# A change to a kernel

A Trainium2 kernel in Tile. Each change is traced through the code before it is run; then its result is given, and at the end why.

## The inputs

From the reference program:

~~~python
D_MODEL = 2048
BATCH = 1
SEQ = 256
DEPTH = 2
N_META = 16
EPS = 1e-6
NEG = -1e30
ATT_BLOCK = 128
SWA_HEADS = 16
SWA_KV_HEADS = 4
SWA_HEAD_DIM = 64
SWA_WINDOW = 128
MLA_HEADS = 16
MLA_Q_RANK = 512
MLA_KV_RANK = 256
MLA_NOPE_DIM = 64
MLA_ROPE_DIM = 32
MLA_V_DIM = 64
ROPE_THETA = 10000.0
REC_EXPAND = 128
REC_HEADS = D_MODEL // REC_EXPAND
REC_VDIM = D_MODEL // REC_HEADS
REC_CHUNK = 64
D_FF = 5632
CONV_WIDTH = 3
N_ATT_LAYERS = (DEPTH + 1) // 2
N_REC_LAYERS = DEPTH // 2
SWA_Q = SWA_HEADS * SWA_HEAD_DIM
SWA_KV = SWA_KV_HEADS * SWA_HEAD_DIM
ATT_IN = SWA_Q + 2 * SWA_KV + MLA_Q_RANK + MLA_KV_RANK + MLA_ROPE_DIM
ATT_OUT = SWA_Q + MLA_HEADS * MLA_V_DIM
REC_K = REC_HEADS * REC_EXPAND
REC_V = REC_HEADS * REC_VDIM
REC_IN = 2 * REC_K + 2 * REC_V
kernel_name = 'hybrid_swa_mla_hgrn2_convffn_meta'
_drawn_inputs = setup_inputs
def setup_inputs(seed: int = 0) -> dict:
    key = jax.random.key(seed)
    ks = jax.random.split(key, 24)
    f32 = jnp.float32
    def w(k, shape, fan_in):
        return jax.random.normal(k, shape, f32) * (fan_in ** -0.5)
    def gain(k, shape):
        return 1.0 + 0.02 * jax.random.normal(k, shape, f32)
    NA, NR = N_ATT_LAYERS, N_REC_LAYERS
    return {
        'x': jax.random.normal(ks[0], (BATCH, SEQ, D_MODEL), f32),
        'meta_tokens': jax.random.normal(ks[1], (N_META, D_MODEL), f32),
        'mix_norm': gain(ks[2], (DEPTH, D_MODEL)),
        'ffn_norm': gain(ks[3], (DEPTH, D_MODEL)),
        'final_norm': gain(ks[4], (D_MODEL,)),
        'att_w_in': w(ks[5], (NA, D_MODEL, ATT_IN), D_MODEL),
        'att_sinks': 0.5 * jax.random.normal(ks[6], (NA, SWA_HEADS), f32),
        'mla_q_norm': gain(ks[7], (NA, MLA_Q_RANK)),
        'mla_w_uq': w(ks[8], (NA, MLA_Q_RANK, MLA_HEADS * (MLA_NOPE_DIM + MLA_ROPE_DIM)), MLA_Q_RANK),
        'mla_kv_norm': gain(ks[9], (NA, MLA_KV_RANK)),
        'mla_w_ukv': w(ks[10], (NA, MLA_KV_RANK, MLA_HEADS * (MLA_NOPE_DIM + MLA_V_DIM)), MLA_KV_RANK),
        'att_w_out': w(ks[11], (NA, ATT_OUT, D_MODEL), ATT_OUT),
        'rec_w_in': w(ks[12], (NR, D_MODEL, REC_IN), D_MODEL),
        'rec_lower_bounds': jax.random.normal(ks[13], (NR, REC_K), f32),
        'rec_out_norm': gain(ks[14], (NR, REC_VDIM)),
        'rec_w_out': w(ks[15], (NR, REC_V, D_MODEL), REC_V),
        'ffn_w_up': w(ks[16], (DEPTH, D_MODEL, D_FF), D_MODEL),
        'ffn_w_gate': w(ks[17], (DEPTH, D_MODEL, D_FF), D_MODEL),
        'ffn_conv_w': w(ks[18], (DEPTH, CONV_WIDTH, D_FF), CONV_WIDTH),
        'ffn_conv_b': 0.01 * jax.random.normal(ks[19], (DEPTH, D_FF), f32),
        'ffn_w_down': w(ks[20], (DEPTH, D_FF, D_MODEL), D_FF),
    }
def setup_inputs(seed=0):
    import zlib
    import numpy as np
    out = dict(_drawn_inputs(seed))
    spreads = {}
    factors = {'mix_norm': 3.524,
     'final_norm': 8.204,
     'att_sinks': 64.0,
     'mla_q_norm': 8.0,
     'mla_kv_norm': 8.0,
     'rec_out_norm': 18.172,
     'ffn_conv_b': 39.971,
     'ffn_norm': 8.0}
    for name, (base, spread) in spreads.items():
        noise = np.random.default_rng([zlib.crc32(name.encode()), seed]).standard_normal(out[name].shape)
        drawn = base * np.exp(spread * noise) if base else spread * noise
        out[name] = jnp.asarray(drawn.astype(out[name].dtype))
    for name, factor in factors.items():
        out[name] = (out[name] * factor).astype(out[name].dtype)
    return out
~~~

## The kernel

This version passes the check below. Parts that the changes do not touch are left out, as marked.

~~~python
from contextlib import ExitStack
from itertools import chain
import concourse.bass as bass
import concourse.tile as tile
from concourse import mybir
from concourse._compat import with_exitstack
F = mybir.dt.float32
R = mybir.dt.float32r
U8 = mybir.dt.uint8
AF = mybir.ActivationFunctionType
OP = mybir.AluOpType
PSUM = bass.MemoryType.PSUM
P = 128
D = 2048
NK = D // P
NM = 16
T = 272
# ... lines 18 to 20 left out
KP = 4
CW = 256
@with_exitstack
def trunk_kernel(ctx, tc, x, meta_tokens, mix_norm, ffn_norm, final_norm, att_w_in, att_sinks,
# ... lines 25 to 27 left out
    V, S, G, PE = nc.vector, nc.scalar, nc.gpsimd, nc.tensor
    const = ctx.enter_context(tc.tile_pool(name="const", bufs=1))
    raws = ctx.enter_context(tc.tile_pool(name="raws", bufs=3))
    his = ctx.enter_context(tc.tile_pool(name="his", bufs=4))
    los = ctx.enter_context(tc.tile_pool(name="los", bufs=4))
    nrm = ctx.enter_context(tc.tile_pool(name="nrm", bufs=1))
    psm = ctx.enter_context(tc.tile_pool(name="psm", bufs=4, space=PSUM))
    psa = ctx.enter_context(tc.tile_pool(name="psa", bufs=1, space=PSUM))
    def exp_ln_tables(after=None):
# ... lines 37 to 41 left out
    ctx.enter_context(tc.manual_schedule(engines={mybir.EngineType.PE}))
    ident = const.tile([P, P], F, name="ident")
    G.memset(ident, 0.0)
    G.affine_select(ident, ident, pattern=[[-1, P]], compare_op=OP.not_equal, fill=1.0, base=0,
                    channel_multiplier=1)
    ones = const.tile([P, P], F, name="ones")
    G.memset(ones, 1.0)
    epsc = const.tile([P, 1], F, name="epsc")
    G.memset(epsc, EPS)
    hs = const.tile([P, NK, T], F, name="hs")
    xs = const.tile([P, NK, 2, T], R, name="xs")
    xh, xl = xs[:, :, 0, :], xs[:, :, 1, :]
    gains = const.tile([P, 71], F, name="gains")
    MIX, QN, KVN, RON, FFN = 0, 32, 36, 38, 39
    convs = const.tile([P, 2, 4, 44], F, name="convs")
    later = []
    def load_vectors(pool, rows, n, at_once=False):
        base = rows[0][1]
        g_n = pool.tile([n, P], F, name=f"g_n{base}")
        for src, r, k in rows:
            later.append(lambda src=src, r=r, k=k: nc.sync.dma_start(g_n[r - base:r - base + k, :], src))
            if at_once:
                later.pop()()
        def turn():
            pg = psm.tile([P, n], F, name="mm")
            PE.transpose(pg, g_n, ident[:n, :n])
            V.tensor_copy(gains[:, base:base + n], pg)
        return turn
    def load_convs(pool):
        c_n = pool.tile([88, 2, 2, P], F, name="c_n")
        later.extend([
            lambda: nc.sync.dma_start(c_n[:, :, 0], ffn_conv_w[:, 0:2].rearrange("l w (k p) -> (w k) l p", p=P)),
            lambda: nc.sync.dma_start(c_n[:44, :, 1], ffn_conv_w[:, 2].rearrange("l (k p) -> k l p", p=P)),
            lambda: nc.sync.dma_start(c_n[44:, :, 1], ffn_conv_b.rearrange("l (k p) -> k l p", p=P))])
        def turn():
            pc = psm.tile([P, 4, 88], F, name="mm")
            for i in range(4):
                PE.transpose(pc[:, i], c_n[:, i // 2, i % 2], ident[:88, :88])
            V.tensor_copy(convs.rearrange("p l w k -> p (l w k)"), pc.rearrange("p i k -> p (i k)"))
        return turn
    def spread(steps):
        for _ in steps:
            if later:
                later.pop(0)()
            yield
    turns_of = [0, 0]
    def fetch(w, k0, nk, c0, ncols=CW):
        raw = raws.tile([P, nk, ncols], F, name="raw")
        nc.sync.dma_start(raw, w[k0 * P:(k0 + nk) * P, c0:c0 + ncols].rearrange("(k p) c -> p k c", p=P))
        return raw
    def split(raw):
        hi = his.tile(list(raw.shape), R, name="hi")
        lo = los.tile(list(raw.shape), R, name="lo")
        S.copy(hi, raw)
        V.tensor_sub(lo, raw, hi.bitcast(F))
        return hi, lo
    def piece(w, k0, nk, c0, ncols=CW):
        return split(fetch(w, k0, nk, c0, ncols))
    def mm3(ps, wh, wl, mh, ml, start, stop):
# ... lines 101 to 111 stand in the diff
                    hi, lo = ws[o // per]
                    cs = slice((o % per) * P, (o % per + 1) * P)
                    mm3(p[:, :n], hi[:, k, cs], lo[:, k, cs], mh, ml, a + k == 0, a + k == nk - 1)
                yield
    def banks(n=2):
        return [psm.tile([P, T], F, name="mm") for _ in range(n)]
    def project(w, c0, k0, nk, mov, n):
        ps = banks()
        for _ in stream(ps, w, c0, k0, nk, mov, n):
            pass
        return ps
    def weave(main, filler):
        for n in main:
            for _ in range(n):
                next(filler, None)
    def drain(gen):
        for _ in gen:
            pass
    def movx(t0):
        return lambda k: (xh[:, k, t0:T], xl[:, k, t0:T])
    acc = nrm.tile([P, T], F, name="acc")
    def prep_hi(i, gcol, t0=0):
        S.activation(xh[:, i, t0:], hs[:, i, t0:], AF.Copy, scale=gains[:, gcol + i:gcol + i + 1])
    def prep_lo(i, gcol, t0=0):
        g = gains[:, gcol + i:gcol + i + 1]
        V.scalar_tensor_tensor(xl[:, i, t0:], hs[:, i, t0:], g, xh[:, i, t0:].bitcast(F), op0=OP.mult,
                               op1=OP.subtract)
    def prep(i, gcol, t0=0, adder=V):
        prep_hi(i, gcol, t0)
        prep_lo(i, gcol, t0)
        squares(hs[:, i, t0:], i == 0, t0, None, adder)
    def squares(src, first, t0=0, a=None, adder=V):
        a = acc if a is None else a
        n = src.shape[-1]
        if first:
            S.activation(a[:, t0:t0 + n], src, AF.Square)
            return
        sq = nrm.tile([P, T], F, name="sq", bufs=2)
        S.activation(sq[:, :n], src, AF.Square)
        adder.tensor_add(a[:, t0:t0 + n], a[:, t0:t0 + n], sq[:, :n])
    def rstd_of(dim, t0=0, a=None, name="rstd"):
        a = acc if a is None else a
        n = T - t0
        ps = psa.tile([P, T], F, name="s", bufs=2)
        PE.matmul(ps[:, :n], ones, a[:, t0:], start=True, stop=True)
        v = nrm.tile([P, T], F, name="nv")
        V.tensor_scalar(v[:, :n], ps[:, :n], 1.0 / dim, EPS, op0=OP.mult, op1=OP.add)
        y = nrm.tile([P, T], F, name=name)
        S.activation(y[:, t0:], v[:, :n], AF.Ln)
        S.activation(y[:, t0:], y[:, t0:], AF.Exp, scale=-0.5)
        w = nrm.tile([P, T], F, name="nw")
        V.tensor_mul(w[:, :n], y[:, t0:], y[:, t0:])
        V.tensor_mul(w[:, :n], w[:, :n], v[:, :n])
# ... lines 165 to 231 stand in the diff
            G.memset(m_swa, 0.0)
            for c in (0, 2):
                G.affine_select(m_swa[:, c], m_swa[:, c], pattern=[[-1, P]], compare_op=OP.is_ge, fill=NEG,
                                base=0, channel_multiplier=1)
            G.affine_select(m_swa[:, 1], m_swa[:, 1], pattern=[[1, P]], compare_op=OP.is_gt, fill=NEG,
                            base=0, channel_multiplier=-1)
            m_q2 = at.tile([P, 2, P], F, name="m_q2")
            G.memset(m_q2, 0.0)
            G.affine_select(m_q2[:, 1], m_q2[:, 1], pattern=[[-1, P]], compare_op=OP.is_ge, fill=NEG,
                            base=0, channel_multiplier=1)
            m_m3 = at.tile([P, T], F, name="m_m3")
            m_s3 = at.tile([P, 144], F, name="m_s3")
            def last_masks():
                keys, rel, tok = [at.tile([P, 384], F, name="sc", bufs=3) for _ in range(3)]
                G.iota(tok[:, :P].rearrange("p (a b) -> p a b", b=32), pattern=[[0, 4], [1, 32]], base=240,
                       channel_multiplier=0, allow_small_or_imprecise_dtypes=True)
                tokc = at.tile([P, 2], F, name="mx", bufs=4)[:, 0:1]
                V.scalar_tensor_tensor(tok[:, P:2 * P], ident, 1.0, tok[:, :P], op0=OP.mult, op1=OP.mult,
                                       accum_out=tokc)
                G.iota(keys[:, :T], pattern=[[1, T]], base=0, channel_multiplier=0,
                       allow_small_or_imprecise_dtypes=True)
                V.tensor_scalar(rel[:, :T], keys[:, :T], tokc, None, op0=OP.subtract)
                V.tensor_scalar(m_m3, rel[:, :T], 0.0, NEG, op0=OP.is_gt, op1=OP.mult)
                V.tensor_scalar(m_s3, rel[:, P:T], -127.0, NEG, op0=OP.is_lt, op1=OP.mult)
                V.tensor_add(m_s3, m_s3, m_m3[:, P:])
            sink = at.tile([P, 16], F, name="sink")
            nsink = at.tile([P, 16], F, name="nsink")
            sink3 = at.tile([P, 4], F, name="sink3")
            nsink3 = at.tile([P, 4], F, name="nsink3")
            oh = at.tile([P, 8, T], R, name="oh")
            ol = at.tile([P, 8, T], R, name="ol")
            qh = at.tile([P, 4, T], R, name="qh")
            ql = at.tile([P, 4, T], R, name="ql")
            ckv = at.tile([P, 2, T], F, name="ckv")
            kvh = at.tile([P, 2, 384], R, name="kvh")
            kvl = at.tile([P, 2, 384], R, name="kvl")
            cs = at.tile([P, 2, T], F, name="cs")
            swap = [(i + 16) % 32 for i in range(32)]
            kr = at.tile([P, 2, T], F, name="kr")
            qacc = at.tile([P, T], F, name="qacc")
# ... lines 272 to 277 stand in the diff
                    sc = at.tile([P, 384], F, name="sc", bufs=3)
                mx = at.tile([P, 2], F, name="mx", bufs=4)
                parts = [(0, n1), (n1, n)] if n2 else [(0, n1)]
                c = len(parts)
                for q, (a, b) in enumerate(parts):
                    m = mask[q] if isinstance(mask, tuple) else mask[:, a:b]
                    V.tensor_tensor_reduce(sc[:, a:b], ps[:, a:b], m, scale=1.0, scalar=-3e38,
                                           op0=OP.add, op1=OP.max, accum_out=mx[:, q:q + 1])
                nm = at.tile([P, 2], F, name="nm", bufs=4)
                if nsnk is not None:
                    V.tensor_scalar(nm[:, :c], mx[:, :c], -scale, nsnk, op0=OP.mult, op1=OP.min)
                else:
                    V.tensor_scalar(nm[:, :c], mx[:, :c], -scale, None, op0=OP.mult)
                sm = at.tile([P, 2], F, name="sm", bufs=4)
                for q, (a, b) in enumerate(parts):
                    S.activation(sc[:, a:b], sc[:, a:b], AF.Exp, scale=scale, bias=nm[:, q:q + 1],
                                 accum_out=sm[:, q:q + 1])
                if snk is not None:
                    es = at.tile([P, 2], F, name="es", bufs=4)
                    S.activation(es[:, :c], nm[:, :c], AF.Exp, bias=snk)
                    V.tensor_add(sm[:, :c], sm[:, :c], es[:, :c])
                ri = at.tile([P, 2], F, name="ri", bufs=4)
                V.reciprocal(ri[:, :c], sm[:, :c])
                for q, (a, b) in enumerate(parts):
                    V.tensor_scalar(sc[:, a:b], sc[:, a:b], ri[:, q:q + 1], None, op0=OP.mult)
                return sc
            def out_split(ps, h_ap, l_ap):
                S.copy(h_ap, ps)
                V.tensor_sub(l_ap, ps, h_ap.bitcast(F))
            def halves_out(po, h0, val, pieces):
                for c, (a, b, prob) in enumerate(pieces):
                    for pp in range(2):
                        PE.matmul(po[64 * pp:64 * pp + 64, a:b], val(c, h0 + pp), prob(h0 + pp), start=(c == 0),
                                  stop=(c == len(pieces) - 1), skip_group_check=True)
            def out_part(k0, nk, xs, g):
                ps = banks()
                yield from stream(ps, w_out, g * CW, k0, nk, xs, T)
                for o in range(2):
                    V.tensor_add(hs[:, 2 * g + o, :], hs[:, 2 * g + o, :], ps[o])
            halves = [out_part(0, 8, lambda k: (oh[:, k, :], ol[:, k, :]), g) for g in range(8)]
            quarters = [out_part(8, 4, lambda k: (xh[:, 8 + k, :], xl[:, 8 + k, :]), g) for g in range(8)]
            with tc.tile_pool(name="swa", bufs=1, reuse_waits="tile") as sw:
                ks = sw.tile([P, 2, 4, T], R, name="ks")
                vz = sw.tile([P, 3, 4, 64], F, name="vz")
                p3 = [sw.tile([P, 256], F, name=f"p3_{i}") for i in range(2)]
                for i in range(2):
                    G.memset(p3[i], 0.0)
# ... lines 325 to 345 stand in the diff
                scale = 64.0 ** -0.5
                qas = {}
                cqs = []
# ... lines 349 to 377 stand in the diff
                        yield
                def swa(j):
                    qa = qas[j]
                    pt_s = at.tile([P, 4, 416], F, name="pt_s", bufs=2)
                    p3t = sw.tile([P, 4, 16], F, name="p3t", bufs=2)
                    es = {}
                    def product(ps, q, j, a, b):
                        PE.matmul(ps, q, ks[:, 0, j, a:b], start=True, stop=False)
                        PE.matmul(ps, q, ks[:, 1, j, a:b], start=False, stop=True)
                    def scores(i):
                        h = 4 * j + i
                        ss = psa.tile([P, 384], F, name="s", bufs=2)
                        product(ss[:, :P], qa[:, i, :P], j, 0, P)
                        product(ss[:, P:], qa[:, i, P:256], j, 0, 256)
                        es[i] = softmax(ss, P, 256, m_swa.rearrange("p a b -> p (a b)"), scale,
                                        sink[:, h:h + 1], nsink[:, h:h + 1])
                    yield 3 if j else 6
                    s3 = psa.tile([P, 144], F, name="s", bufs=2)
                    product(s3, lasts[j].rearrange("p h t -> p (h t)"), j, P, T)
                    e3 = softmax(s3, 144, 0, m_s3, scale, sink3[:, j:j + 1], nsink3[:, j:j + 1], p3[j % 2])
                    scores(0)
                    yield 4
                    for i in range(4):
                        if i < 3:
                            scores(i + 1)
                            yield 2
                        if i == 0:
                            t3 = psa.tile([P, 2, P], F, name="t", bufs=2)
                            for k in range(2):
                                PE.transpose(t3[:, k, :], e3[:, k * P:(k + 1) * P], ident)
                            t3v = t3.rearrange("q k (h t) -> q k h t", t=32)[:, :, :, 16:]
                            S.copy(pt_s[:, :, 400:], t3v[:, 0])
                            S.copy(p3t, t3v[:, 1])
                        tt = psa.tile([P, 384], F, name="t", bufs=2)
                        for k in range(3):
                            PE.transpose(tt[:, k * P:(k + 1) * P], es[i][:, k * P:(k + 1) * P], ident)
                        S.copy(pt_s[:, i, 0:256], tt[:, 0:256])
                        V.tensor_copy(pt_s[:, i, 272:400], tt[:, 256:384])
                        yield 3
# ... lines 417 to 423 left out
                def latent_q(g):
                    ps = banks()
                    yield from stream(ps, w_in, 1536 + g * CW, 0, NK, movx(0), T)
                    for o in range(2):
                        cq = at.tile([P, T], F, name="cq", bufs=2) if g else ckv[:, o, :]
                        cqs.append(cq)
                        V.tensor_mul(cq, ps[o], rs)
                        squares(cq, g + o == 0, 0, qacc)
                def latent_q_norm():
                    rq = rstd_of(512, 0, qacc, "rq")
                    for c, cq in enumerate(cqs):
                        V.scalar_tensor_tensor(cq, cq, gains[:, QN + c:QN + c + 1], rq, op0=OP.mult, op1=OP.mult)
                        S.copy(qh[:, c, :], cq)
                        V.tensor_sub(ql[:, c, :], cq, qh[:, c, :].bitcast(F))
                def latent_kv():
                    ps = banks()
                    for n, _ in enumerate(stream(ps, w_in, 2048, 0, NK, movx(0), T)):
                        if n == 3:
                            latent_q_norm()
                        yield
                    for o in range(2):
                        V.tensor_mul(ckv[:, o, :], ps[o], rs)
                        squares(ckv[:, o, :], o == 0, 0, kvacc)
                def latent_kv_norm():
                    rkv = rstd_of(256, 0, kvacc, "rkv")
                    for o in range(2):
                        V.scalar_tensor_tensor(ckv[:, o, :], ckv[:, o, :], gains[:, KVN + o:KVN + o + 1],
                                               rkv, op0=OP.mult, op1=OP.mult)
                        S.copy(kvh[:, o, :T], ckv[:, o, :])
                        V.tensor_sub(kvl[:, o, :T], ckv[:, o, :], kvh[:, o, :T].bitcast(F))
                def rotary():
                    pr = psm.tile([P, T], F, name="mm")
                    for a in range(0, NK, 8):
                        raw = raws.tile([P, 8, 32], F, name="raw")
                        nc.sync.dma_start(raw, w_in[a * P:(a + 8) * P, 2304:2336].rearrange("(k p) c -> p k c", p=P))
                        wr = his.tile([P, 8, P], R, name="hi")
                        G.memset(wr[:, :, 64:].bitcast(F), 0.0)
                        S.copy(wr[:, :, 0:32], raw)
                        V.tensor_sub(wr[:, :, 32:64], raw, wr[:, :, 0:32].bitcast(F))
                        for k in range(8):
                            for n, m in enumerate((xh, xl)):
                                PE.matmul(pr, wr[:, k, :], m[:, a + k, :], start=(a + k + n == 0),
                                          stop=(a + k == NK - 1 and n == 1))
                            if k % 2:
                                yield
                        if a == 0:
                            latent_kv_norm()
                    S.copy(kr[0:32, 0, :], pr[32:64])
                    V.tensor_add(kr[0:32, 0, :], kr[0:32, 0, :], pr[0:32])
                    V.tensor_mul(kr[0:32, 0, :], kr[0:32, 0, :], rs[0:32])
                    V.stream_shuffle(kr[0:32, 1, :], kr[0:32, 0, :], swap)
# ... lines 475 to 489 stand in the diff
                    weave(swa(j), filler)
                for _ in filler:
                    next(halves[0], None)
            with tc.tile_pool(name="mla", bufs=1, reuse_waits="tile") as ml:
                p3 = [ml.tile([P, 384], F, name="mp3")] * 2
                km = [ml.tile([P, 4, T], F, name=f"km{i}") for i in range(2)]
                vz = [ml.tile([P, 3, 4, 64], F, name=f"mvz_{i}") for i in range(2)]
                for i in range(2):
                    G.memset(p3[i], 0.0)
                    S.copy(km[i][64:96], kr[0:32, 0:1, :].to_broadcast([32, 4, T]))
                scale = 96.0 ** -0.5
                qms = {}
                def heads(g):
                    b = g % 2
                    qms[g] = qm = ml.tile([P, 4, T], F, name="qm", bufs=2)
                    ps = banks(3 if g else 2)
                    if not g:
                        ps.append(psa.tile([P, T], F, name="t", bufs=2))
                    for a in range(0, 4, 2):
# ... lines 509 to 511 left out
                        hi = his.tile([P, 2, 384], R, name="hi")
                        lo = los.tile([P, 2, 384], R, name="lo")
                        rv = raw.rearrange("p k (h c) -> p k h c", c=96)
                        for d0, n in ((0, 64), (64, 32)):
                            d = slice(4 * d0, 4 * (d0 + n))
                            hv = hi[:, :, d].rearrange("p k (h c) -> p k h c", c=n)
                            S.copy(hv, rv[:, :, :, d0:d0 + n])
                            V.tensor_sub(lo[:, :, d].rearrange("p k (h c) -> p k h c", c=n), rv[:, :, :, d0:d0 + n],
                                         hv.bitcast(F))
                        for k in range(2):
                            for o in range(3):
                                d = slice(o * P, (o + 1) * P)
                                mm3(ps[o], hi[:, k, d], lo[:, k, d], qh[:, a + k, :], ql[:, a + k, :],
                                    a + k == 0, a + k == 3)
                            yield
                    for i in range(4):
                        a = slice(64 * (i % 2), 64 * (i % 2) + 64)
                        S.copy(qm[0:64, i, :], ps[i // 2][a])
# ... lines 530 to 532 left out
                    V.tensor_mul(t1, ps[2], cs[:, 0, :])
                    V.tensor_mul(t2, t2, cs[:, 1, :])
                    V.tensor_add(t1, t1, t2)
                    for i in range(4):
                        S.copy(qm[64:96, i, :], t1[32 * i:32 * i + 32])
                    raw = raws.tile([P, 2, 512], F, name="raw")
                    nc.sync.dma_start(raw, w_ukv[:, 512 * g:512 * (g + 1)].rearrange("(k p) c -> p k c", p=P))
                    hi = his.tile([P, 2, 2, 256], R, name="hi")
                    lo = los.tile([P, 2, 2, 256], R, name="lo")
                    rv = raw.rearrange("p k (h s d) -> p k s h d", s=2, d=64)
                    for s in range(2):
                        S.copy(hi[:, :, s, :].rearrange("p k (h d) -> p k h d", d=64), rv[:, :, s])
                        V.tensor_sub(lo[:, :, s, :].rearrange("p k (h d) -> p k h d", d=64), rv[:, :, s],
                                     hi[:, :, s, :].rearrange("p k (h d) -> p k h d", d=64).bitcast(F))
                    ps = banks()
                    for o in range(2):
                        for k in range(2):
                            mm3(ps[o], hi[:, k, 0, o * P:(o + 1) * P], lo[:, k, 0, o * P:(o + 1) * P],
# ... lines 551 to 610 left out
                drain(halves[0])
                for g, more in enumerate((halves[1:3], halves[3:5], halves[5:8], quarters)):
                    filler = chain(heads(g + 1) if g < 3 else (), *more)
                    weave(mla(g), filler)
                    drain(filler)
# ... lines 616 to 625 left out
    def ffn(l, t_a, t_u, t_x):
        na, nu = T - t_a, T - t_u
        rs = None
        lead = 2 if t_a == 0 else 0
        with tc.tile_pool(name=f"ffn{l}", bufs=2) as fp:
            for f0, nf in ((0, 12), (12, 12), (24, 12), (36, 8)):
                hh = fp.tile([P, 12, T], R, name="hh", bufs=1)
                hl = fp.tile([P, 12, T], R, name="hl", bufs=1)
                for f in range(0, nf, 2):
                    c0 = (f0 + f) * P
                    pa = project(ffn_w_gate[l], c0, 0, NK, movx(t_a), na)
                    if rs is None:
                        rs = rstd_of(D, t_x)
# ... lines 639 to 683 left out
    def recurrence():
# ... lines 685 to 687 left out
        w_in, w_out = rec_w_in[0], rec_w_out[0]
# ... lines 689 to 693 left out
        with tc.tile_pool(name="rec", bufs=1) as rp:
# ... lines 695 to 721 left out
            rs = [None]
# ... lines 723 to 740 left out
            def heads(pr):
                c0 = pr * CW
# ... lines 743 to 781 left out
                for n, _ in enumerate(stream(ps, w_in, 6144 + c0, 0, NK, movx(t_o), no)):
                    if n == 11:
                        for k0, k1 in ((0, 3), (3, 5)):
                            pt = psa.tile([P, 3, P], F, name="t", bufs=2)
# ... lines 786 to 911 left out
            drain(heads(0))
            for pr in range(8):
                filler = heads(pr + 1) if pr < 7 else chain(*[out_half(0, g) for g in range(8)])
                weave(mix(pr), filler)
                drain(filler)
            for g in range(8):
                drain(out_half(8, g))
    rows = {}
    unturned = []
    def turn_some():
        for c in unturned[:2]:
            pt = psa.tile([P, 2, P], F, name="t", bufs=2)
# ... lines 924 to 927 left out
    def up_both(c0):
        ps = [psm.tile([P, 512], F, name="mm") for _ in range(2)]
        for a in range(0, NK, KP):
            hi, lo = piece(ffn_w_up[1], a, KP, c0)
            for k in range(KP):
                for o in range(2):
                    cs = slice(o * P, (o + 1) * P)
# ... lines 935 to 939 left out
    def down_rows(g, f0, nf, hh, hl):
        on, gain = rows["on"], rows["gain"]
        cs = slice(512 * g, 512 * (g + 1))
        ps = [psm.tile([P, 512], F, name="mm") for _ in range(2)]
        final = f0 + nf == 44
        if not (final and g == 3):
            for a in range(0, nf, 2):
                hi, lo = piece(ffn_w_down[1], f0 + a, 2, 512 * g, 512)
# ... lines 948 to 952 left out
        else:
            ws = [piece(ffn_w_down[1], f0 + a, 2, 512 * g, 512) for a in range(0, nf, 2)]
        for b in range(2):
            if final and g == 3:
                t = slice(b * P, (b + 1) * P)
                for k in range(nf):
                    hi, lo = [w[:, k % 2, :] for w in ws[k // 2]]
# ... lines 960 to 968 left out
    def last_norm(b):
# ... lines 970 to 974 left out
        S.activation(r, r, AF.Exp, scale=-0.5)
# ... lines 976 to 979 left out
        for g in range(4):
            cs = slice(512 * g, 512 * (g + 1))
# ... lines 982 to 996 left out
    nc.sync.dma_start(gain, bass.AP(tensor=final_norm.tensor, offset=final_norm.offset, ap=[[0, P], [1, D]]))
# ... lines 998 to 1028 left out
~~~

## The check

Each version is built for the chip and then run in the instruction-level simulator with its race detector on. The run must end, and the outputs must be finite and agree with the reference within bounds. A version can fail by a data race, a semaphore race, a deadlock, NaN or inf, wrong values, a read of memory that it has not written, or a refusal by the build. The simulator fills memory that was never written with NaN and refuses most reads of bytes that still belong to an earlier tile. Tile gives a tile its slot at its first write; tiles of one tag take their slots in the order in which the code first writes them, while other ready work may be reordered; a deadlock over slots is found when the kernel is built.

## Change 1, to the kernel above

~~~diff
--- before.py
+++ after.py
@@ -101,11 +101,16 @@
         PE.matmul(ps, wh, mh, start=start, stop=False)
         PE.matmul(ps, wh, ml, start=False, stop=False)
         PE.matmul(ps, wl, mh, start=False, stop=stop)
-    def stream(ps, w, c0, k0, nk, mov, n):
+    def stream(ps, w, c0, k0, nk, mov, n, ahead=False):
         per = CW // P
+        def pieces(a):
+            return [piece(w, k0 + a, min(KP, nk - a), c0 + c * CW) for c in range(len(ps) // per)]
+        after = pieces(0) if ahead else None
         for a in range(0, nk, KP):
             b = min(KP, nk - a)
-            ws = [piece(w, k0 + a, b, c0 + c * CW) for c in range(len(ps) // per)]
+            ws = after if ahead else pieces(a)
+            if ahead and a + KP < nk:
+                after = pieces(a + KP)
             for k in range(b):
                 mh, ml = mov(a + k)
                 for o, p in enumerate(ps):
@@ -165,67 +170,8 @@
         V.tensor_scalar(w[:, :n], w[:, :n], -0.5, 1.5, op0=OP.mult, op1=OP.add)
         V.tensor_mul(y[:, t0:], y[:, t0:], w[:, :n])
         return y
-    with tc.tile_pool(name="start", bufs=1) as st:
-        m_n = st.tile([NM, D], F, name="m_n")
-        x_n = st.tile([P, 2, D], F, name="x_n")
-        def load(c):
-            cs = slice(c * 512, (c + 1) * 512)
-            for b in range(2):
-                nc.sync.dma_start(x_n[:, b, cs], x[0, b * P:(b + 1) * P, cs])
-        turn_mix = load_vectors(st, [(mix_norm.rearrange("l (k p) -> (l k) p", p=P), MIX, 32)], 32, True)
-        nc.scalar.dma_start(m_n, meta_tokens)
-        ps_kv = banks(4)
-        cuts = [0, 1, 2, *range(4, NK, 2)]
-        parts = {}
-        def fetch_kv(k):
-            n = min([c for c in cuts if c > k] + [NK]) - k
-            parts[k] = fetch(att_w_in[0], k, n, 1024, 512)
-        halves = {}
-        def highs(k):
-            halves[k] = his.tile(list(parts[k].shape), R, name="hi")
-            S.copy(halves[k], parts[k])
-        def lows(k):
-            lo = los.tile(list(parts[k].shape), R, name="lo")
-            V.tensor_sub(lo, parts[k], halves[k].bitcast(F))
-            parts[k] = halves[k], lo
-        def multiply(k):
-            k0 = max(c for c in cuts if c <= k)
-            hi, lo = parts[k0]
-            for o, p in enumerate(ps_kv):
-                cs = slice(o * P, (o + 1) * P)
-                mm3(p, hi[:, k - k0, cs], lo[:, k - k0, cs], xh[:, k, :], xl[:, k, :], k == 0, k == NK - 1)
-        load(0)
-        for k in cuts[:3]:
-            fetch_kv(k)
-        load(1)
-        E = mybir.EngineType
-        with tc.manual_schedule(engines={E.PE, E.DVE, E.Activation}):
-            turn_mix()
-            for i in range(NK + 3):
-                if i < NK:
-                    cs = slice(i * P, (i + 1) * P)
-                    ps = psa.tile([P, T], F, name="t", bufs=2)
-                    PE.transpose(ps[:, 0:NM], m_n[:, cs], ident[:NM, :NM])
-                    PE.transpose(ps[:, NM:NM + P], x_n[:, 0, cs], ident)
-                    PE.transpose(ps[:, NM + P:], x_n[:, 1, cs], ident)
-                    V.tensor_copy(hs[:, i, :], ps)
-                    prep_hi(i, MIX)
-                if 0 < i <= NK:
-                    prep_lo(i - 1, MIX)
-                    squares(hs[:, i - 1, :], i == 1, 0, None, G)
-                if i - 1 in halves:
-                    lows(i - 1)
-                if i in parts:
-                    highs(i)
-                    more = [c for c in cuts if c not in parts]
-                    if more:
-                        fetch_kv(more[0])
-                if i in (3, 7):
-                    load(i // 4 + 2)
-                if i >= 3:
-                    multiply(i - 3)
     def attention():
-        rs = rstd_of(D)
+        rs = None
         w_in, w_uq, w_ukv, w_out = att_w_in[0], mla_w_uq[0], mla_w_ukv[0], att_w_out[0]
         with tc.tile_pool(name="att", bufs=1, reuse_waits="tile") as at:
             m_swa = at.tile([P, 3, P], F, name="m_swa")
@@ -272,6 +218,102 @@
             kvacc = at.tile([P, T], F, name="kvacc")
             G.memset(kvh[:, :, T:].bitcast(F), 0.0)
             G.memset(kvl[:, :, T:].bitcast(F), 0.0)
+            later.extend([
+                lambda: nc.sync.dma_start(sink, bass.AP(tensor=att_sinks.tensor, offset=att_sinks.offset,
+                                                        ap=[[0, P], [1, 16]])),
+                *[lambda r=r: nc.sync.dma_start(sink3[32 * r:32 * (r + 1), :],
+                                                bass.AP(tensor=att_sinks.tensor, offset=att_sinks.offset + r,
+                                                        ap=[[0, 32], [4, 4]])) for r in range(4)],
+                lambda: nc.sync.dma_start(cs, rope.rearrange("i p t -> p i t"))])
+            turn_norms = load_vectors(at, [(mla_q_norm.rearrange("l (k p) -> (l k) p", p=P), QN, 4),
+                                           (mla_kv_norm.rearrange("l (k p) -> (l k) p", p=P), KVN, 2),
+                                           (rec_out_norm, RON, 1)], 7)
+            turns = [load_vectors(at, [(ffn_norm.rearrange("l (k p) -> (l k) p", p=P), FFN, 32)], 32),
+                     load_convs(at)]
+            ps_kv = banks(4)
+            E = mybir.EngineType
+            by_hand = {E.PE, E.DVE, E.Activation}
+            with tc.tile_pool(name="start", bufs=1) as st:
+                m_n = st.tile([P, 2, P], F, name="m_n")
+                x_n = st.tile([P, 2, D], F, name="x_n")
+                def load(c0, n):
+                    nc.sync.dma_start(x_n[:, :, c0:c0 + n], x[0, :, c0:c0 + n].rearrange("(b p) c -> p b c", b=2))
+                def idle():
+                    ps = psa.tile([P, P], F, name="s", bufs=2)
+                    PE.matmul(ps, ones, ones, start=True, stop=True)
+                turn_mix = load_vectors(st, [(mix_norm.rearrange("l (k p) -> (l k) p", p=P), MIX, 32)], 32, True)
+                nc.scalar.dma_start(m_n, meta_tokens.rearrange("(j t) (k p) -> (t k) j p", j=2, p=P))
+                cuts = [0, 1, 2, *range(4, NK, 2)]
+                parts, split_ = {}, {}
+                def fetch_kv(k):
+                    n = min([c for c in cuts if c > k] + [NK]) - k
+                    parts[k] = fetch(w_in, k, n, 1024, 512)
+                def highs(k):
+                    if k not in parts:
+                        return
+                    split_[k] = his.tile(list(parts[k].shape), R, name="hi")
+                    S.copy(split_[k], parts[k])
+                def lows(k):
+                    if k not in split_:
+                        return
+                    lo = los.tile(list(parts[k].shape), R, name="lo")
+                    V.tensor_sub(lo, parts[k], split_[k].bitcast(F))
+                    parts[k] = split_.pop(k), lo
+                    rest = [c for c in cuts if c not in parts]
+                    if rest:
+                        fetch_kv(rest[0])
+                def multiply(k):
+                    k0 = max(c for c in cuts if c <= k)
+                    hi, lo = parts[k0]
+                    for o, p in enumerate(ps_kv):
+                        cols = slice(o * P, (o + 1) * P)
+                        mm3(p, hi[:, k - k0, cols], lo[:, k - k0, cols], xh[:, k, :], xl[:, k, :], k == 0, k == NK - 1)
+                load(0, 256)
+                fetch_kv(0)
+                load(256, 256)
+                fetch_kv(1)
+                fetch_kv(2)
+                load(512, 512)
+                with tc.manual_schedule(engines=by_hand):
+                    for _ in range(4):
+                        idle()
+                    turn_mix()
+                    for j in range(2):
+                        ps = psa.tile([P, 8, NK], F, name="t", bufs=2)
+                        PE.transpose(ps.rearrange("p t k -> p (t k)"), m_n[:, j, :], ident)
+                        V.tensor_copy(hs[:, :, 8 * j:8 * j + 8], ps.rearrange("p t k -> p k t"))
+                    for i in range(NK + 2):
+                        if i < NK:
+                            cols = slice(i * P, (i + 1) * P)
+                            ps = psa.tile([P, 2, P], F, name="t", bufs=2)
+                            for b in range(2):
+                                PE.transpose(ps[:, b, :], x_n[:, b, cols], ident)
+                            V.tensor_copy(hs[:, i, NM:], ps.rearrange("p b t -> p (b t)"))
+                            prep_hi(i, MIX)
+                            if i < 2:
+                                idle()
+                                idle()
+                        if 0 < i <= NK:
+                            prep_lo(i - 1, MIX)
+                            squares(hs[:, i - 1, :], i == 1, 0, None, V if i > 14 else G)
+                        if i < 6:
+                            lows(i - 1)
+                            highs(i)
+                        else:
+                            lows(i)
+                        if i >= 5:
+                            highs(i + 1)
+                        if i in (1, 5):
+                            load((i // 4 + 2) * 512, 512)
+                        if i == 6:
+                            last_masks()
+                        if i == 12:
+                            for n, v in ((nsink, sink), (nsink3, sink3)):
+                                V.tensor_scalar(n, v, -1.0, None, op0=OP.mult)
+                        if i > 3 and later:
+                            later.pop(0)()
+                        if i >= 2:
+                            multiply(i - 2)
             def softmax(ps, n1, n2, mask, scale, snk, nsnk, sc=None):
                 n = n1 + n2
                 if sc is None:
@@ -325,21 +367,23 @@
                 vt = [at.tile([P, 384], F, name="sc", bufs=3) for _ in range(2)]
                 for o in range(2):
                     G.memset(vt[o][:, T:], 0.0)
-                    V.tensor_mul(vt[o][:, :T], ps_kv[2 + o], rs)
-                for o in range(2):
-                    kf = at.tile([P, T], F, name="cq", bufs=2)
-                    V.tensor_mul(kf, ps_kv[o], rs)
-                    for jh in range(2):
-                        a = slice(jh * 64, jh * 64 + 64)
-                        j = 2 * o + jh
-                        S.copy(ks[a, 0, j, :], kf[a])
-                        G.tensor_sub(ks[a, 1, j, :], kf[a], ks[a, 0, j, :].bitcast(F))
-                for p in range(2):
-                    a, b = slice(p * 64, p * 64 + 64), slice(64 - p * 64, 128 - p * 64)
-                    nc.gpsimd.dma_start(ks[b, :, p::2, :], ks[a, :, p::2, :])
+                def keys():
+                    kfs = [at.tile([P, T], F, name="cq", bufs=2) for _ in range(2)]
+                    for o in range(2):
+                        V.tensor_mul(kfs[o], ps_kv[o], rs)
+                        for jh in range(2):
+                            a = slice(jh * 64, jh * 64 + 64)
+                            j = 2 * o + jh
+                            S.copy(ks[a, 0, j, :], kfs[o][a])
+                            G.tensor_sub(ks[a, 1, j, :], kfs[o][a], ks[a, 0, j, :].bitcast(F))
+                    for o in range(2):
+                        V.tensor_mul(vt[o][:, :T], ps_kv[2 + o], rs)
+                    for p in range(2):
+                        a, b = slice(p * 64, p * 64 + 64), slice(64 - p * 64, 128 - p * 64)
+                        nc.gpsimd.dma_start(ks[b, :, p::2, :], ks[a, :, p::2, :])
                 def values():
                     for o in range(2):
-                        pt = psa.tile([P, 3, P], F, name="t", bufs=2)
+                        pt = psa.tile([P, 3, P], F, name="s", bufs=2)
                         for k in range(3):
                             PE.transpose(pt[:, k, :], vt[o][:, k * P:(k + 1) * P], ident)
                         S.copy(vz[:, :, 2 * o:2 * o + 2, :], pt.rearrange("q k (j d) -> q k j d", d=64))
@@ -349,29 +393,18 @@
                 lasts = {}
                 def queries(j, ps=None):
                     ps = ps or banks()
-                    yield from stream(ps, w_in, j * CW, 0, NK, movx(0), T)
+                    yield from stream(ps, w_in, j * CW, 0, NK, movx(0), T, j < 2)
                     qas[j] = qa = sw.tile([P, 4, T], R, name="qa", bufs=2)
-                    for o in range(2):
-                        qf = at.tile([P, T], F, name="cq", bufs=2)
-                        V.tensor_mul(qf, ps[o], rs)
+                    qfs = [at.tile([P, T], F, name="cq", bufs=2) for _ in range(2)]
+                    for o in range(2):
+                        V.tensor_mul(qfs[o], ps[o], rs)
+                    for o in range(2):
                         for p in range(2):
                             a, b = slice(p * 64, p * 64 + 64), slice(64 - p * 64, 128 - p * 64)
-                            S.copy(qa[a, 2 * o + p, :], qf[a])
-                            V.tensor_sub(qa[b, 2 * o + p, :], qf[a], qa[a, 2 * o + p, :].bitcast(F))
+                            S.copy(qa[a, 2 * o + p, :], qfs[o][a])
+                            V.tensor_sub(qa[b, 2 * o + p, :], qfs[o][a], qa[a, 2 * o + p, :].bitcast(F))
                     lasts[j] = sw.tile([P, 4, 32], R, name="qlast", bufs=2)
                     S.copy(lasts[j], qa[:, :, 240:].bitcast(F))
-                turn_norms = load_vectors(sw, [(mla_q_norm.rearrange("l (k p) -> (l k) p", p=P), QN, 4),
-                                               (mla_kv_norm.rearrange("l (k p) -> (l k) p", p=P), KVN, 2),
-                                               (rec_out_norm, RON, 1)], 7)
-                later.extend([
-                    lambda: nc.sync.dma_start(sink, bass.AP(tensor=att_sinks.tensor, offset=att_sinks.offset,
-                                                            ap=[[0, P], [1, 16]])),
-                    *[lambda r=r: nc.sync.dma_start(sink3[32 * r:32 * (r + 1), :],
-                                                    bass.AP(tensor=att_sinks.tensor, offset=att_sinks.offset + r,
-                                                            ap=[[0, 32], [4, 4]])) for r in range(4)],
-                    lambda: nc.sync.dma_start(cs, rope.rearrange("i p t -> p i t"))])
-                turns = [load_vectors(sw, [(ffn_norm.rearrange("l (k p) -> (l k) p", p=P), FFN, 32)], 32),
-                         load_convs(sw)]
                 def turned():
                     for t in turns:
                         t()
@@ -475,15 +508,27 @@
                     for i in range(2):
                         V.tensor_mul(kr[0:32, i, :], kr[0:32, i, :], cs[0:32, i, :])
                     V.tensor_add(kr[0:32, 0, :], kr[0:32, 0, :], kr[0:32, 1, :])
-                drain(spread(queries(0, [psa.tile([P, T], F, name="t", bufs=2) for _ in range(2)])))
-                for a, b in ((sink, nsink), (sink3, nsink3)):
-                    V.tensor_scalar(b, a, -1.0, None, op0=OP.mult)
-                values()
-                turn_norms()
-                last_masks()
+                def at_steps(steps, calls):
+                    for n, _ in enumerate(steps):
+                        if n in calls:
+                            calls[n]()
+                        yield
+                with tc.manual_schedule(engines=by_hand):
+                    first = queries(0, [psa.tile([P, T], F, name="t", bufs=2) for _ in range(2)])
+                    second = queries(1)
+                    for n in range(NK):
+                        next(first)
+                        if later:
+                            later.pop(0)()
+                        if n == 1:
+                            rs = rstd_of(D)
+                        if n == 5:
+                            keys()
+                    next(second)
+                    drain(first)
                 turns_of[:] = [0, 2]
-                filler = chain(queries(1), latent_q(0), queries(2), turned(), queries(3), latent_q(1), latent_kv(),
-                               rotary())
+                filler = chain(at_steps(second, {1: values, 6: turn_norms}), latent_q(0), queries(2), turned(),
+                               queries(3), latent_q(1), latent_kv(), rotary())
                 for j in range(4):
                     while j not in qas:
                         next(filler)
~~~

### Trace

1. Hunks in order.
 - `stream` gains `ahead`: tags raw, hi, lo are first written one group earlier.
 - The old "start" block goes. `rs = rstd_of(D)` becomes `rs = None`.
 - The at pool gains g_n32, g_n39, c_n and the `later` DMAs. A nested "start" pool has m_n [128,2,128] and x_n, `idle()` on psa tag "s", new trip numbers, and `last_masks` and nsink inside the loop.
 - `keys()` replaces the inline key code. `values` moves from tag "t" to "s".
 - `queries` allocates two cq tiles at once. The sw vector loads go.
 - A by_hand block interleaves `first` and `second`, and `at_steps` places `values` and `turn_norms`.

2. Prefetch in `stream`. With two ps tiles, `len(ps) // per` = 1 piece per group. At a=0 `after` is group 0; `ws` takes it and `after` becomes group 4. At a=4, `ws` is group 4 and group 8 is fetched. At a=12, `a + KP < nk` is 16<16, so nothing is fetched. Two hi and two lo are live against four slots. `next(second)` adds two when `first` has finished its sixteen steps. The hi order is f0, f4, f8, f12, s0, s4; s0 takes a slot whose PE readers stand earlier in the code. No cycle follows.

3. Does the key/value split happen before use? cuts = 0,1,2,4,6,8,10,12,14.
 - i=0: highs(0).
 - i=1: lows(0), fetch 4, highs(1).
 - i=2: lows(1), fetch 6, highs(2), multiply(0).
 - i=3: lows(2), fetch 8, and highs(3) returns.
 - i=4: highs(4).
 - i=5: lows(4), fetch 10, highs(5) returns, highs(6).
 - i=6: lows(6), fetch 12, multiply(4).
 - i=8: lows(8), fetch 14, multiply(6).
 - i=13: highs(14); i=14: lows(14); i=16: multiply(14); i=17: multiply(15) on k0=14.
 
 No cut is missed or split twice. xl for k is written at i=k+1 and multiplied at i=k+2.

4. Slots in that loop. raw has three: 0, 1, 2 are fetched, and 4 follows lows(0), the last reader of slot 0. hi has four: 0, 1, 2, 4 fill them, and the fifth, cut 6 at i=5, needs multiply(0), issued at i=2. Cut 8 at i=7 needs multiply(1), at i=3. Every wait points backwards in program order, so the hand-ordered PE, DVE and Activation streams cannot form a ring here.

5. Meta tokens. `"(j t) (k p) -> (t k) j p"` with j=2 gives t=8, k=16, 128 partitions; the offset is t*2048+k*128 = 128*(16t+k), a single step. The transpose puts p on partitions and (t k) on columns, ps is [P,8,16], and the copy views it `p k t`, shape [P,16,8], into `hs[:, :, 8j:8j+8]`. Token 8j+t, block k is right. x columns go to `hs[:, i, 16:272]`, 256 wide, the width of two transposes.

6. x_n loads: columns 0-255, 256-511 and 512-1023 before the loop, 1024-1535 at i=1, 1536-2047 at i=5. Trip 8 reads 1024 and trip 12 reads 1536. All are written earlier, and Tile supplies the waits.

7. Are moved vectors read before their load? `later` holds sink, four sink3, cs, three norms, one ffn, three convs: 13. Pops start at i=4: sink at 4, sink3 at 5-8, cs at 9, norms 10-12, ffn 13, convs 14-16. nsink and nsink3 at i=12 read sink and sink3, already written in code order. `turn_mix` pops its own lambda immediately, taking the last list element, so the queue is undisturbed. `turn_norms` runs after all of it and before `latent_q_norm` uses QN.

8. `last_masks` at i=6 takes three sc slots, which its own readers release; vt then takes two. vt columns from T are set by `G.memset(vt[o][:, T:], 0.0)` before `keys`, and the rest by the multiply. `values` reads all 384. The local name `keys` inside `last_masks` does not touch the function `keys`.

9. `rs` ordering. `rs` is a variable of `attention`, read by nested functions when called. It is set at n=1; `keys` runs at n=5 and the queries' products after sixteen steps. acc is complete by i=16: its first square comes at i=1, and the last two adds run on DVE, ordered with GpSimd's adds through acc's dependencies.

10. PSUM. Tags mm 4, s 2, t 2 make eight banks. First writes of mm: pg of `turn_mix`, the four ps_kv, then `second`'s two. Could `next(second)` stall for ever on ps_kv? `keys` at n=5 reads all four, ahead of it in DVE order. `first` holds both t banks until `drain(first)`; `rstd_of` uses s, and `values` now uses s too, so nothing asks for t meanwhile. `idle` tiles have no reader, but their only accessor is the matmul, so they are released. Had `values` run before `drain(first)`, its old tag could have mattered; it runs in the filler.

11. Does swa(0) reach vz before `values`? qas[0] is set by `drain(first)`, so the weave starts at once. `yield 6` runs six filler steps, n=0..5, and `values` is called at n=1. vz is therefore written before any probability product can be issued. `turn_norms` at n=6 needs one mm bank; `second` holds two of four.

12. cq slots: kfs takes two, read by Activation and GpSimd in `keys`; qfs takes two after those reads. With two slots, creating both before the multiplies fits. In `queries` the S and V reads follow both products. Start quadrants of paired SBUF inputs match: qfs[a] with qa[a], kfs[a] with ks[a].

13. Space. The start pool is 1024+16384+512 = 17920 bytes. swa takes 8704+3072+2048+8704+1024+512 = 24064 in its place later, so start does not set the peak. at grows by 512+512+2048 = 3072 bytes, taken from sw, so only the mla span grows. The total there cannot be formed, since mla lines are left out, and growth is small. sw reuses start's bytes, whose readers all precede it in code.

14. Engines. GpSimd gets no PSUM operand: adds use acc and sq, and subtractions use kfs and ks. The Trainium skill (PSUM page) bars GpSimd and DMA from PSUM; `keys` moves PSUM out through DVE. Whether left-out lines use the old outer `E` cannot be seen.

15. Weighing. The riskiest new access is the mm and t bank use across `first`, `keys` and `second`; the `keys()` call at n == 5, before `next(second)`, closes it. No printed line fails, so a pass is expected, with residual doubt over mla space and hidden lines.

Verdict before the run: it passes the check (chance of passing: 83 in 100).

### Result

The version passed the check. It also gave the right result on a Trainium2 chip.

## Why change 1 passed

A near version read memory that it had not written, or went out of bounds:

~~~text
RuntimeError: Attempt to read data for sbuf tensor sink3_116 (id: 20) accessed memory that's partially uninitialized
~~~

From that version to this one:

~~~diff
--- before.py
+++ after.py
@@ -219,7 +219,4 @@
             G.memset(kvh[:, :, T:].bitcast(F), 0.0)
             G.memset(kvl[:, :, T:].bitcast(F), 0.0)
-            turn_norms = load_vectors(at, [(mla_q_norm.rearrange("l (k p) -> (l k) p", p=P), QN, 4),
-                                           (mla_kv_norm.rearrange("l (k p) -> (l k) p", p=P), KVN, 2),
-                                           (rec_out_norm, RON, 1)], 7)
             later.extend([
                 lambda: nc.sync.dma_start(sink, bass.AP(tensor=att_sinks.tensor, offset=att_sinks.offset,
@@ -229,4 +226,7 @@
                                                         ap=[[0, 32], [4, 4]])) for r in range(4)],
                 lambda: nc.sync.dma_start(cs, rope.rearrange("i p t -> p i t"))])
+            turn_norms = load_vectors(at, [(mla_q_norm.rearrange("l (k p) -> (l k) p", p=P), QN, 4),
+                                           (mla_kv_norm.rearrange("l (k p) -> (l k) p", p=P), KVN, 2),
+                                           (rec_out_norm, RON, 1)], 7)
             turns = [load_vectors(at, [(ffn_norm.rearrange("l (k p) -> (l k) p", p=P), FFN, 32)], 32),
                      load_convs(at)]
@@ -308,5 +308,5 @@
                         if i == 6:
                             last_masks()
-                        if i == 11:
+                        if i == 12:
                             for n, v in ((nsink, sink), (nsink3, sink3)):
                                 V.tensor_scalar(n, v, -1.0, None, op0=OP.mult)
~~~

The fragile place is the queue `later`, drained one lambda per trip by `if i > 3 and later: later.pop(0)()`, while the same loop reads what those lambdas load. A DMA not yet popped is not yet written into the program, so a reader placed before it has no writer to wait for.

Here the queue starts with `sink`, four `sink3` parts, then `cs`. They go out at i=4, 5 to 8, and 9. The `nsink3` product stands under `if i == 12`, so all 128 partitions of `sink3` have a writer ahead of it.

In the near version the three norm loads came first, taking i=4 to 6. `sink` left at 7 and the `sink3` parts at 8, 9, 10 and 11. The read stood under `if i == 11`, above the pop in the same trip, so only r=0, 1 and 2 had been issued. Partitions 96 to 127 were unwritten, which is the message's "partially uninitialized" on `sink3_116`. By this count either edit alone would have cured it (not run).

The deciding rule, a load must stand in the code before its first reader, follows from the popping order and the check's ban on unwritten reads. The chip run was also right.

The trace in hindsight. Step 7 decided it: 13 entries, popped from i=4 to i=16, with `sink3` at 5-8 ahead of the read at i=12. It closes exactly the place where the near version broke, though it does not note that the read stands above the pop within a trip. Step 15 ranked the mm and t banks as riskiest; the near run shows the `sink3` read as a real break point.

Step 13 left the mla total open, and step 14 the left-out uses of the old `E`; the result settles both as harmless to this build and run.

To carry over. Where deferred loads are issued one per loop trip, count the queue position of each load against the trip of its first reader, including whether the reader stands above or below the pop in that trip.
